# A change to a kernel

A Trainium2 kernel in raw Bass. Each change is traced through the code before it is run; then its result is given, and at the end why.

## The inputs

From the reference program:

~~~python
D_MODEL = 1024
BATCH = 1
SEQ = 256
DEPTH = 1
GRID_W = 64
HEAD_DIM = 64
N_HEADS_DIL = 8
N_HEADS_NA = 8
WIDTH_DIL = N_HEADS_DIL * HEAD_DIM
WIDTH_NA = N_HEADS_NA * HEAD_DIM
DIL_PATTERNS = ((128, 1), (512, 4), (2048, 16))
QUERY_BLOCK = 64
NA_ROWS_MAX = 8
NA_COLS = 16
T5_BUCKETS = 32
T5_MAX_DISTANCE = 1024
D_FF = 2816
CONV_WIDTH = 3
RMS_EPS = 1e-6
IN_SPLITS = (WIDTH_DIL, WIDTH_DIL, WIDTH_DIL, WIDTH_NA, WIDTH_NA, WIDTH_NA, D_MODEL, D_MODEL)
IN_COLS = sum(IN_SPLITS)
DEPTH_2 = 2
MOBA_HEADS = 8
MOBA_BLOCK = 256
MOBA_TOPK = 3
SB_HEADS = 8
MLA_HEADS = 8
MLA_Q_LORA = 256
MLA_KV_LORA = 128
MLA_NOPE = 64
MLA_ROPE = 32
MLA_V = 64
MLA_QK = MLA_NOPE + MLA_ROPE
ROPE_THETA = 500000.0
PARTIAL_ROT = HEAD_DIM // 4
Q_BLOCK = 128
N_BRANCH = 3
BRANCH_W = 512
N_SUB = 3
EPS = 1e-6
MOBA_W = MOBA_HEADS * HEAD_DIM
SB_W = SB_HEADS * HEAD_DIM
SPLIT_1 = 3 * MOBA_W
SPLIT_2 = SPLIT_1 + 3 * SB_W
SPLIT_3 = SPLIT_2 + MLA_Q_LORA
SPLIT_4 = SPLIT_3 + MLA_KV_LORA
def setup_inputs(seed=0):
    out = dict(first_inputs(seed))
    for name, value in second_inputs(seed + 1).items():
        if name != "x":
            out[name + "_2"] = value
    return out
def setup_inputs(seed=0):
    import zlib
    import numpy as np
    out = dict(_drawn_inputs(seed))
    spreads = {}
    factors = {'g_mix': 5.625, 'g_ffn': 3.05, 'conv_b': 5.983, 'mla_q_norm_2': 5.852}
    for name, (base, spread) in spreads.items():
        noise = np.random.default_rng([zlib.crc32(name.encode()), seed]).standard_normal(out[name].shape)
        drawn = base * np.exp(spread * noise) if base else spread * noise
        out[name] = __import__('jax').numpy.asarray(drawn.astype(out[name].dtype))
    for name, factor in factors.items():
        out[name] = (out[name] * factor).astype(out[name].dtype)
    return out
~~~

## The kernel

This version passes the check below. Parts that the changes do not touch are left out, as marked.

~~~python
from contextlib import ExitStack
import numpy as np
import concourse.bass as bass
from concourse import mybir
F32 = mybir.dt.float32
F32R = mybir.dt.float32r
ACT = mybir.ActivationFunctionType
ALU = mybir.AluOpType
P = 128
SEQ = 256
D = 1024
KT = D // P
HEADS = 8
HD = 64
D_FF = 2816
FT = D_FF // P
# ... lines 17 to 19 left out
LAYERS = 2
# ... lines 21 to 25 left out
CH = 16 * P
RAW = 3
SPLIT = 3
# ... lines 29 to 32 left out
IN_STEP = 56
# ... lines 34 to 52 left out
NAMES = chunk_names()
AT = {n: c for c, n in enumerate(NAMES)}
# ... lines 55 to 62 left out
for l, first in enumerate(OUT_OF):
# ... lines 64 to 66 left out
    slot, before, newest = [], [], {}
# ... lines 68 to 74 left out
SLOT, SLOT_BEFORE = weight_slots()
# ... lines 76 to 83 left out
TURNS = [u for u in UNITS if u != WIDE]
BANK = {u: i % 2 for i, u in enumerate(TURNS)}
# ... lines 86 to 89 left out
ADA_ONCE = 48
ADA_LAYER = 72
ADA_ALL = ADA_ONCE + LAYERS * ADA_LAYER
# ... lines 93 to 95 left out
    at = [-1] * ADA_START
# ... lines 97 to 114 left out
    at, out = 0, {}
# ... lines 116 to 123 left out
CCOL, NCCOL = columns(("ident", P), ("ones", P), ("causal", TRI))
# ... lines 125 to 131 left out
    def up(self, *labels, n=1):
        self.count += n
        for label in labels:
            self.seen[label] = self.count
        return self.sem, n
    def at(self, label):
        return self.sem, (1 if self.known is None else self.known[label])
def program(nc, d, known):
    with ExitStack() as ctx:
        def sb(name, shape, dt=F32, scope=ctx):
            return scope.enter_context(nc.sbuf_tensor(name, shape, dt))
        raw = sb("raw", [P, RAW, CH])
        sb("weight_shift", [P, 56])
        hi = [sb(f"hi{i}", [P, CH], F32R) for i in range(SPLIT)]
        lo = [sb(f"lo{i}", [P, CH], F32R) for i in range(SPLIT)]
# ... lines 147 to 156 stand in the diff
        work_all = sb("work", [P, 4, 2 * SEQ])
        work = [work_all[:, i, :] for i in range(4)]
        par = sb("par", [P, NPCOL])
        lpar = sb("lpar", [P, LAYERS, NLCOL])
# ... lines 161 to 174 left out
        with ExitStack() as scope:
            act_hi = sb("act_hi", [P, FT, SEQ], F32R, scope)
            act_lo = sb("act_lo", [P, FT, SEQ], F32R, scope)
# ... lines 178 to 201 left out
            bias = [sb(f"bias{i}", [P, 2 * SEQ], F32, scope) for i in range(3)]
        with ExitStack() as scope:
            ada_s = sb("ada_s", [P, ADA_START - NADA, D], F32, scope)
        with ExitStack() as scope:
# ... lines 206 to 211 stand in the diff
        nps = ctx.enter_context(nc.psum_tensor("nps", [P, 512], F32))
        rows = nc.dram_tensor("rows", (len(ROWS_OF), D), F32).ap()
        signals = {}
        def signal(name):
            signals[name] = Signal(ctx.enter_context(nc.semaphore(name)), name, known)
            return signals[name]
        s_cond_in, s_x_in, s_par_in, s_con_in = signal("cond_in"), signal("x_in"), signal("par_in"), signal("con_in")
        s_causal_in = signal("causal_in")
        s_bcon_in, s_lpar_in, s_dcon_in = signal("bcon_in"), signal("lpar_in"), signal("dcon_in")
# ... lines 221 to 227 left out
        s_mm, s_scored, s_turned, s_pv = signal("mm"), signal("scored"), signal("turned"), signal("pv")
        s_summed, s_across = signal("summed"), signal("across")
        s_hi, s_taken_a, s_silu = signal("hi"), signal("taken_a"), signal("silu")
        s_x_squared = signal("x_squared")
        s_squared, s_r, s_h_hi, s_part_a = signal("squared"), signal("r"), signal("h_hi"), signal("part_a")
        s_whole, s_act_hi = signal("whole"), signal("act_hi")
        s_exped, s_pt_copied, s_logged, s_w = signal("exped"), signal("pt_copied"), signal("logged"), signal("w")
        s_o_hi, s_gated, s_conved, s_lat_hi = signal("o_hi"), signal("gated"), signal("conved"), signal("lat_hi")
        s_tanh, s_merged_hi = signal("tanh"), signal("merged_hi")
        s_lo, s_taken_v, s_ada_used, s_mods = signal("lo"), signal("taken_v"), signal("ada_used"), signal("mods")
        s_maxed, s_normed, s_o_taken, s_sp, s_d = (signal("maxed"), signal("normed"), signal("o_taken"),
# ... lines 239 to 245 stand in the diff
        ident = con[:, CCOL["ident"]]
        ones = con[:, CCOL["ones"]]
        def two(ap):
            return ap.rearrange("p (a t) -> p a t", a=2)
# ... lines 250 to 293 left out
        turned_at = [pt[:], nps[:], att[:, 0, :], att[:, 1, :]]
        def turned_tile(t):
            return work[t // 2][:, t % 2 * SEQ:(t % 2 + 1) * SEQ]
        def across(t):
# ... lines 298 to 303 stand in the diff
            slot = ada_slot(h)
            return ada_w[slot][:] if slot < NADA else ada_s[:, slot - NADA, :]
        block = ctx.enter_context(nc.Block())
        @block.sync
        def _(eng):
            def load_chunk(c):
                if c >= RAW:
                    eng.wait_ge(*s_lo.at(c - RAW))
                eng.dma_start(raw[:, c % RAW, :], d["w"][c]).then_inc(*s_arrived[c % RAW].up(c, n=16))
            def load_ada(h):
                if h >= ADA_START:
                    eng.wait_ge(*s_ada_used.at(h - NADA if h >= ADA_START + NADA else h - ADA_START))
                eng.dma_start(ada_buffer(h), d["ada"][h]).then_inc(*s_ada_in[ada_slot(h)].up(h, n=16))
# ... lines 317 to 386 left out
        def _(eng):
            mm = nc.tensor.matmul
# ... lines 389 to 392 left out
            def free_bank(unit):
                if unit == WIDE:
                    return bank_of(unit)
                if unit in BEFORE:
                    before = BEFORE[unit]
                    eng.wait_ge(*(s_taken_v if taken_by_vector(before) else s_taken_a).at(before))
                return lin[:, BANK[unit], :]
            def fm(name):
                c = AT[name]
                eng.wait_ge(*s_lo.at(c))
                out = free_bank((c, 0))
                s = SLOT[c]
                for j in range(2):
                    for t in range(KT):
# ... lines 407 to 412 stand in the diff
                for i, name in enumerate(names):
                    c = AT[name]
                    eng.wait_ge(*s_lo.at(c))
                    out = free_bank((c, 0))
                    outs.append(out)
                    for t in (0, 2, 1, 3, 4, 5, 6, 7):
                        if i == 0:
                            eng.wait_ge(*(s_h_hi_v if t in (2, 3) else s_h_hi).at((tag, t)))
                        for j in range(2):
                            b = slice((j * KT + t) * P, (j * KT + t + 1) * P)
                            o = out[:, j * SEQ:(j + 1) * SEQ]
                            mm(o, hi[SLOT[c]][:, b], h_hi[:, t, :], start=t == 0 and j == 0, stop=False,
                               skip_group_check=True)
                            mm(o, lo[SLOT[c]][:, b], h_hi[:, t, :], start=False, stop=False, skip_group_check=True)
                for i, name in enumerate(names):
# ... lines 428 to 435 left out
                    ins.then_inc(*s_mm.up((c, 0), c))
            def fm_start(tag, one, two):
                outs = {}
                def first_part(name, tiles):
                    c = AT[name]
                    for t in tiles:
                        if name == one:
                            eng.wait_ge(*(s_h_hi_v if t in (2, 3, 6, 7) else s_h_hi).at((tag, t)))
                        for j in range(2):
                            b = slice((j * KT + t) * P, (j * KT + t + 1) * P)
                            o = outs[name][:, j * SEQ:(j + 1) * SEQ]
                            mm(o, hi[SLOT[c]][:, b], h_hi[:, t, :], start=t == 0 and j == 0, stop=False,
                               skip_group_check=True)
# ... lines 449 to 459 left out
                eng.wait_ge(*s_lo.at(AT[one]))
# ... lines 461 to 465 left out
                eng.wait_ge(*s_lo.at(AT[two]))
                outs[two] = free_bank((AT[two], 0))
                first_part(two, (0, 1, 2, 3, 4, 5, 6, 7))
                second_part(one, range(4, KT)).then_inc(*s_mm.up((AT[one], 0), AT[one]))
                second_part(two, range(KT)).then_inc(*s_mm.up((AT[two], 0), AT[two]))
            def tm(name):
                c = AT[name]
                eng.wait_ge(*s_lo.at(c))
# ... lines 474 to 480 left out
                ins.then_inc(*s_mm.up((c, 0), c))
            def branch(name):
# ... lines 483 to 487 left out
                eng.wait_ge(*s_lo.at(c))
                s = SLOT[c]
                for part in range(2):
# ... lines 491 to 496 left out
                    ins.then_inc(*s_mm.up((c, part), *([c] if part else [])))
            def latent_q(name):
                c = AT[name]
                eng.wait_ge(*s_lat_lo.at(name[0]))
                eng.wait_ge(*s_lo.at(c))
                s = SLOT[c]
                for part in range(3):
# ... lines 504 to 509 left out
                    ins.then_inc(*s_mm.up((c, part), *([c] if part == 2 else [])))
            def latent_kv(name):
                c = AT[name]
                eng.wait_ge(*s_lo.at(c))
                s = SLOT[c]
                for part in range(4):
# ... lines 516 to 525 left out
                    ins.then_inc(*s_mm.up((c, part), *([c] if part == 3 else [])))
# ... lines 527 to 577 left out
            def down(stage):
# ... lines 579 to 644 left out
            def turned(l, heads, s):
                kind, h = heads[s]
                w = work[s % 2]
                if kind == "sb":
                    eng.wait_ge(*s_sp.at((l, s)))
                    bank = score_bank(heads, s)
                    mm(bank[:, 0:SEQ], dcon[:, DCOL["neg_tri"]], w[:, 0:SEQ], start=False, stop=False,
                       skip_group_check=True)
                    mm(bank[:, P:SEQ], dcon[:, DCOL["neg_ones"]], w[:, SEQ:TRI], start=False, stop=True,
                       skip_group_check=True)
                    ins = mm(bank[:, SEQ:TRI], dcon[:, DCOL["neg_tri"]], w[:, SEQ:TRI], start=False, stop=True,
                             skip_group_check=True)
# ... lines 657 to 668 left out
            def values(l, heads, s):
# ... lines 670 to 672 left out
                if h % 4 == 0:
                    if kind == "mla":
                        eng.wait_ge(*s_taken_v.at((AT[f"{l}.ukv"], 3)))
# ... lines 676 to 681 left out
                for u in range(2):
                    for i in range(2):
# ... lines 684 to 688 left out
                        else:
                            ins = mm(out[:, q0:SEQ], v[:, 1, cols], w[:, SEQ:2 * SEQ - q0], start=False, stop=True,
                                     skip_group_check=True)
                ins.then_inc(*s_pv.up((l, s + 1)))
            def latent_sums(l):
# ... lines 694 to 697 left out
                mm(nps[:, SEQ:2 * SEQ], ones, sq[:, 2, :], start=True, stop=True).then_inc(*s_summed.up(l + ".lat"))
# ... lines 699 to 721 left out
            for k in range(2, FT):
                fm(f"o.up.{k}")
            down("o.down")
            for l in map(str, range(LAYERS)):
# ... lines 726 to 732 stand in the diff
                tm(f"{l}.moba.v0")
                fm(f"{l}.moba.q1")
                eng.wait_ge(*s_dcon_in.at("dcon"))
                mixing(l, MIX_HEADS, MIX_SLOTS, {11: lambda: latent_sums(l)})
                out_proj(l)
# ... lines 738 to 744 stand in the diff
            act = nc.scalar.activation
            def split(c):
                eng.wait_ge(*s_arrived[c % RAW].at(c))
                if SLOT_BEFORE[c] is not None:
                    eng.wait_ge(*s_mm.at(SLOT_BEFORE[c]))
                act(hi[SLOT[c]][:], raw[:, c % RAW, :], ACT.Copy).then_inc(*s_hi.up(c))
            def log_exp():
                nc.scalar.preload_act_table_set("natural_log_exp_and_others")
            def root(tag, a, total_at, rest):
                nc.scalar.drain()
                act(factor[:, a:a + 1], total[:, a, total_at:total_at + 1], ACT.Ln, bias=rest)
                nc.scalar.drain()
                act(factor[:, a:a + 1], factor[:, a:a + 1], ACT.Exp, scale=-0.5).then_inc(*s_r.up((tag, a)))
            def split_behind(name):
                for c in SPLIT_BEHIND.get(AT[name], []):
                    if SLOT_BEFORE[c] == AT[name]:
                        split(c)
            def squares(out, of, a, at):
                return act(out, of, ACT.Square, scale=D ** -0.5, accum_out=total[:, a, at:at + 1])
            def factor_of_first_half(tag, banks):
                eng.wait_ge(*s_mm.at((banks, 0)))
                squares(work[0], att[:, 0, :], 0, 0).then_inc(*s_squared.up((tag, 0)))
                eng.wait_ge(*s_z.at((tag, 0)))
                squares(work[1], att[:, 1, :], 0, 1)
                eng.wait_ge(*s_half_mean.at((tag, 0)))
                root(tag, 0, 1, total_of_half[:, 0:1])
            def square_second_half(tag, banks, n):
                eng.wait_ge(*s_mm.at((banks, 1, n)))
                squares(work[2 + n], att[:, 2 + n, :], 1, 1 - n).then_inc(*s_squared.up((tag, 1, n)))
            def factor_of_second_half(tag, banks):
                square_second_half(tag, banks, 0)
                eng.wait_ge(*s_half_mean.at((tag, 1)))
                root(tag, 1, 1, total_of_half[:, 1:2])
            def factor_of_x(tag, by, a):
# ... lines 779 to 788 left out
                eng.wait_ge(*s_half_mean.at((tag, "x")))
                root(tag, 1, 1, total_of_half[:, 2:3])
            def scaled_quarters(tag, buf):
                nc.scalar.drain()
# ... lines 793 to 806 left out
            def h_first(tag, shift, mods, g):
# ... lines 808 to 812 left out
                for t in (0, 1):
                    from_x(h_hi[:, t, :], t).then_inc(*s_h_hi.up((tag, t)))
                for t in (6, 7):
                    from_x(turned_tile(t), t)
                nc.scalar.drain()
                for t in (4, 5, 6, 7):
                    if t < 6:
                        eng.wait_ge(*s_scaled.at((tag, t)))
                    act(h_hi[:, t, :], turned_tile(t), ACT.Copy).then_inc(*s_h_hi.up((tag, t)))
# ... lines 822 to 838 left out
            def take(name):
# ... lines 840 to 843 left out
                eng.wait_ge(*s_mm.at((c, 0)))
# ... lines 845 to 870 left out
            def take_latent_q(l, part):
                c = AT[l + ".uq"]
                eng.wait_ge(*s_mm.at((c, part)))
                out = m_qr if part == 0 else m_qn[:, 2 * part - 2:2 * part, :]
                act(out, two(lin[:, BANK[(c, part)], :]), ACT.Copy, scale=-MLA_QK ** -0.5).then_inc(
                    *s_taken_a.up((c, part)))
            def take_latent_k(l, part):
                c = AT[l + ".ukv"]
                eng.wait_ge(*s_mm.at((c, part)))
                act(m_kn[:, 2 * part:2 * part + 2, :], two(lin[:, BANK[(c, part)], :]), ACT.Copy).then_inc(
                    *s_taken_a.up((c, part)))
            def exps(l, heads, s):
                kind, h = heads[s]
                w = work[s % 2]
                if kind == "sb":
# ... lines 886 to 889 left out
                    nc.scalar.drain()
                    act(w, w, ACT.Exp, scale=-1.0)
                    nc.scalar.drain()
# ... lines 893 to 900 left out
            def turned(l, heads, s):
# ... lines 902 to 906 left out
                else:
                    n = TRI if kind in ("moba", "mla") else 2 * SEQ
                    eng.wait_ge(*s_turned.at((l, s)))
                    act(w[:, 0:n], turn_bank(s)[:, 0:n], ACT.Copy).then_inc(*s_pt_copied.up((l, s)))
            def o_first(l, s):
                n = s // 2
                eng.wait_ge(*s_pv.at((l, s)))
                act(branch_tiles(l)[0][:, n, :], att[:, 2 + n % 2, 0:SEQ], ACT.Copy).then_inc(*s_o_hi.up((l, n)))
            def merged_first(l, g):
                buf = oa if l == "o" else rb
                eng.wait_ge(*s_merged.at((l, g)))
                act(m_hi[:, g:g + 2, :], buf[:, g:g + 2, :], ACT.Copy, scale=0.5).then_inc(*s_merged_hi.up((l, g)))
            def mixing(l, heads, before, slots, early, first, late):
                n = len(heads)
                last = 1 if l == "o" else 2
                for s in range(len(slots) + 1):
# ... lines 923 to 934 left out
                    if merging:
                        merged_first(l, 4 * int(name.split(".")[2]) + 2)
# ... lines 937 to 940 left out
                    for h in turned_in(heads, s):
                        turned(l, heads, h)
                    for h in valued_in(heads, s):
# ... lines 944 to 953 stand in the diff
            eng.wait_ge(*s_cond_in.at(0))
            act(cs[:], cs[:], ACT.Silu).then_inc(*s_silu.up(0))
            eng.wait_ge(*s_x_in.at("x"))
            eng.wait_ge(*s_eps_made.at("eps"))
            log_exp()
            for a in range(2):
                squares(att[:, 2:4, :], two(x[:, a, :]), a, 0)
                root("norm1", a, 0, eps[:, 0:1])
                nc.scalar.drain()
# ... lines 963 to 971 left out
            for n in ("q0", "k0"):
                take(f"o.dil.{n}")
                split_behind(f"o.dil.{n}")
            mixing("o", ONCE_HEADS, "dil.v0", ONCE_SLOTS, {}, {}, {})
            split(AT["o.out.3"])
            log_exp()
            for k in range(2):
                split_behind(f"o.out.{k}")
            norms("out", "o.out", "norm2", oa[:, 0:8, :])
# ... lines 981 to 989 stand in the diff
                for j in range(2):
                    at = PCOL["conv"].start + 8 * k + 4 * j
                    ins = act(work[k % 2][:, j * SEQ:(j + 1) * SEQ], bank_of((c, 0))[:, j * SEQ:(j + 1) * SEQ],
# ... lines 993 to 1006 stand in the diff
            factor_of_x("0.pre0", "norm3", 0)
            factor_of_x("norm3", "down", 1)
            factor_of_x("0.pre0", "norm3", 1)
            scaled_quarters("0.pre0", flat_f)
            for l in map(str, range(LAYERS)):
                h_first(l + ".pre0", ADA_ONCE + ADA_LAYER * int(l), l + ".0", 16 + 24 * int(l))
                split_behind("o.down.9" if l == "0" else "0.down2.9")
# ... lines 1014 to 1020 stand in the diff
                h_first(l + ".pre1", ADA_ONCE + ADA_LAYER * int(l) + 24, l + ".1", 16 + 24 * int(l) + 8)
                split_behind(f"{l}.down0.9")
                split_behind(f"{l}.down0.10")
                for n in ("q0", "k0", "v0"):
                    take(f"{l}.moba.{n}")
                    split_behind(f"{l}.moba.{n}")
                def square_q():
                    nc.scalar.drain()
                    act(lat_sq[:, 0:2, :], lat[:, 0:2, :], ACT.Square).then_inc(
                        *s_squared.up((l + ".lat", 0)))
                def square_kv():
                    nc.scalar.drain()
                    act(lat_sq[:, 2, :], lat[:, 2, :], ACT.Square).then_inc(
                        *s_squared.up((l + ".lat", 1)))
                def latent_r():
# ... lines 1036 to 1038 left out
                    nc.scalar.drain()
                    act(rs[:], rs[:], ACT.Exp, scale=-0.5).then_inc(*s_r.up(l + ".lat"))
                def latent_first():
                    eng.wait_ge(*s_lat.at(l))
                    act(lat_hi, lat[:, 0:3, :], ACT.Copy).then_inc(*s_lat_hi.up(l))
                def tanh_of(k):
                    out = gate_tiles(l, 2 * k, 2)
                    nc.scalar.drain()
# ... lines 1047 to 1056 left out
                split(AT[f"{l}.out.3"])
                log_exp()
                for k in range(2):
                    split_behind(f"{l}.out.{k}")
                norms(tag, l + ".out", l + ".pre2", rb[:, 0:8, :])
                h_first(l + ".pre2", ADA_ONCE + ADA_LAYER * int(l) + 48, l + ".2", 16 + 24 * int(l) + 16)
                split_behind(f"{l}.out.2")
# ... lines 1064 to 1070 stand in the diff
                    norms("0.post2", "0.down2", "1.pre0", flat_f)
                else:
                    factor_of_first_half("1.post2", "1.down2")
                    square_second_half("1.post2", "1.down2", 1)
                    factor_of_second_half("1.post2", "1.down2")
        @block.vector
        def _(eng):
            ve = nc.vector
            tt, ts, stt = ve.tensor_tensor, ve.tensor_scalar, ve.scalar_tensor_tensor
            ada_done = []
            def split(c):
                eng.wait_ge(*s_hi.at(c))
                tt(lo[SLOT[c]][:], raw[:, c % RAW, :], hi[SLOT[c]][:].bitcast(F32), ALU.subtract).then_inc(
                    *s_lo.up(c))
            def split_behind(name):
                for c in SPLIT_BEHIND.get(AT[name], []):
                    if SLOT_BEFORE[c] == AT[name]:
                        split(c)
# ... lines 1089 to 1095 left out
            def ada(c):
                for h in range(ADA_START, ADA_ALL):
                    if ADA_AT[h] == c + 2:
                        ada_one(h)
            def shift_and_gain(tag, a, b, g, out):
                assert a + 16 <= len(ada_done)
                ve.drain()
                tt(mod[:, a:a + 16], ada_out[:, a:a + 16], b, ALU.add)
                ve.drain()
                stt(out, mod[:, a + 8:a + 16], 1.0, g, ALU.add, ALU.mult).then_inc(*s_mods.up(tag))
                ve.drain()
            def start_gain(t0):
                assert len(ada_done) >= 8 + 2 * t0
                both = slice(0, 16)
                ve.drain()
                tt(two(mod[:, both])[:, :, t0:t0 + 4], two(ada_out[:, both])[:, :, t0:t0 + 4],
                   two(par[:, PCOL["b_ada"]][:, both])[:, :, t0:t0 + 4], ALU.add)
                ve.drain()
                stt(gain[:, t0:t0 + 4], mod[:, 8 + t0:12 + t0], 1.0, par[:, PCOL["g_mix"]][:, t0:t0 + 4], ALU.add,
                    ALU.mult).then_inc(*s_mods.up(("o.0", t0)))
                ve.drain()
            def h_start(tag, t0):
                for t in (t0 + 2, t0 + 3):
                    eng.wait_ge(*s_across.at((tag, t // 2)))
                    ts(h_hi[:, t, :], across(t), gain[:, t:t + 1], mod[:, t:t + 1], ALU.mult, ALU.add).then_inc(
                        *s_h_hi_v.up((tag, t)))
            def rest_of_start(tag, t0):
                for t in range(t0, t0 + 4):
                    eng.wait_ge(*s_whole.at((tag, t)))
                    tt(h_lo[:, t, :], turned_tile(t), h_hi[:, t, :].bitcast(F32), ALU.subtract).then_inc(
# ... lines 1126 to 1131 left out
            def layer_post(l, s):
                a = ADA_ONCE + ADA_LAYER * int(l) + 24 * s + 16
                assert a + 8 <= len(ada_done)
                ve.drain()
                tt(mod[:, a:a + 8], ada_out[:, a:a + 8], lpar[:, int(l), 24 * s + 16:24 * s + 24], ALU.add)
                ve.drain()
# ... lines 1138 to 1140 left out
                ve.drain()
                ts(out, out, 1.0 if s == 1 else 0.5, None, ALU.mult).then_inc(*s_mods.up(f"row {l}.post{s}"))
            def gate_of(a, tag):
                assert a + 8 <= len(ada_done)
                ve.drain()
                tt(mod[:, a:a + 8], ada_out[:, a:a + 8], par[:, PCOL["b_ada"]][:, a:a + 8], ALU.add).then_inc(
                    *s_mods.up("row " + tag))
            def modulated(tag, g):
# ... lines 1149 to 1155 left out
                for t in (2, 3):
                    from_x(h_hi[:, t, :], t).then_inc(*s_h_hi_v.up((tag, t)))
                for t in (4, 5):
                    from_x(turned_tile(t), t).then_inc(*s_scaled.up((tag, t)))
                for t in (4, 5, 6, 7, 0, 1, 2, 3):
# ... lines 1161 to 1164 left out
                    tt(h_lo[:, t, :], turned_tile(t), h_hi[:, t, :].bitcast(F32), ALU.subtract).then_inc(
                        *s_h.up((tag, t)))
            def half_of_result(tag, a):
                ts(total_of_half[:, a:a + 1], total[:, a, 0:1], EPS, None, ALU.add).then_inc(*s_half_mean.up((tag, a)))
            def half_of_x(tag):
                eng.wait_ge(*s_x_squared.at(tag))
                ts(total_of_half[:, 2:3], total[:, 1, 0:1], EPS, None, ALU.add).then_inc(*s_half_mean.up((tag, "x")))
            def times(tag, banks, buf, a, n):
# ... lines 1173 to 1181 left out
                else:
                    eng.wait_ge(*s_mm.at((banks, 1, n) if a else (banks, 0)))
# ... lines 1184 to 1186 left out
            def plus(tag, buf, a, normed):
                ve.drain()
# ... lines 1189 to 1198 left out
            def scaled_x(tag, buf, a):
                buf = by_token(buf)
                eng.wait_ge(*s_r.at((tag, a)))
                if a == 0:
                    ts(buf[:, 0, :], x[:, 0, :], factor[:, 0:1], None, ALU.mult).then_inc(*s_part_v.up((tag, 0)))
                    return
                for q in (1, 3):
                    part = slice(q * SEQ, (q + 1) * SEQ)
                    ts(buf[:, 1, part], x[:, 1, part], factor[:, 1:2], None, ALU.mult).then_inc(
# ... lines 1208 to 1224 left out
            def largest(l, heads, s):
# ... lines 1226 to 1229 left out
                for t in range(2):
                    if kind in ("dil", "na"):
                        cols, add = slice(t * SEQ, (t + 1) * SEQ), bias[s % 3]
                    else:
                        cols, add = slice(t * P, (2 * t + 1) * P), con[:, CCOL["causal"]]
# ... lines 1235 to 1241 left out
            def normed(l, heads, s):
# ... lines 1243 to 1247 left out
                ve.drain()
# ... lines 1249 to 1253 left out
            def softplus(l, heads, s):
# ... lines 1255 to 1257 left out
                ve.drain()
                diagonal = two(w[:])[:, :, 0:P]
                tt(diagonal, diagonal, over(dcon[:, DCOL["sb_mul"]], 2), ALU.mult).then_inc(*s_sp.up((l, s)))
            def log_weights(l, heads, s):
                eng.wait_ge(*s_turned.at((l, s)))
                tt(work[2 + s % 2][:, 0:TRI], score_bank(heads, s)[:, 0:TRI], dcon[:, DCOL["sb_add"]], ALU.add).then_inc(
                    *s_d.up((l, s)))
            def o_second(l, s):
# ... lines 1266 to 1268 left out
                tt(b_lo[:, n, :], att[:, 2 + n % 2, 0:SEQ], b_hi[:, n, :].bitcast(F32), ALU.subtract).then_inc(
                    *s_o_taken.up((l, n)))
            def merge(l, name, part, last):
# ... lines 1272 to 1277 left out
                eng.wait_ge(*s_mm.at((c, part)))
# ... lines 1279 to 1281 left out
                if n == 0:
                    stt(buf, g, 1.0, y, ALU.add, ALU.mult).then_inc(*s_taken_v.up((c, part)))
                else:
                    stt(g, g, 1.0, y, ALU.add, ALU.mult).then_inc(*s_taken_v.up((c, part)))
                    ve.drain()
# ... lines 1287 to 1289 left out
            def merged_second(l, at):
                buf = oa if l == "o" else rb
                eng.wait_ge(*s_merged_hi.at((l, at)))
                stt(m_lo[:, at:at + 2, :], buf[:, at:at + 2, :], 0.5, m_hi[:, at:at + 2, :].bitcast(F32), ALU.mult,
                    ALU.subtract).then_inc(*s_h.up((l + ".merged", at // 2)))
            def take_v(l):
                c = AT[l + ".ukv"]
                for u in range(2):
                    eng.wait_ge(*s_mm.at((c, 2 + u)))
                    ve.tensor_copy(m_v[:, u, :], lin[:, BANK[(c, 2 + u)], :]).then_inc(*s_taken_v.up((c, 2 + u)))
            def rotate_moba(l, n):
# ... lines 1301 to 1303 left out
                ve.drain()
                ve.stream_shuffle(turn_qk, dst, PARTNER_P)
                ve.drain()
                tt(turn_qk, turn_qk, over(dcon[:, DCOL["sin_p"]], 2), ALU.mult)
                tt(dst, dst, over(dcon[:, DCOL["cos_p"]], 2), ALU.mult)
                ve.drain()
                tt(dst, dst, turn_qk, ALU.add).then_inc(*s_rot.up((l, n)))
            def rotate_mla_k(l):
                eng.wait_ge(*s_taken_a.at((AT[f"{l}.lat.1"], 0)))
                ve.stream_shuffle(turn[:, 0, :], lat[:, 3, :], PARTNER_M)
                ve.drain()
                tt(turn[:, 0, :], turn[:, 0, :], dcon[:, DCOL["sin_m"]], ALU.mult)
                tt(lat[:, 3, :], lat[:, 3, :], dcon[:, DCOL["cos_m"]], ALU.mult)
                ve.drain()
                tt(m_kr, lat[:, 3, :], turn[:, 0, :], ALU.add).then_inc(*s_rot.up((l, "mla k")))
            def rotate_mla_q(l):
                eng.wait_ge(*s_taken_a.at((AT[f"{l}.uq"], 0)))
                ve.drain()
                ve.stream_shuffle(turn[:], m_qr, PARTNER_M)
                ve.drain()
                tt(turn[:], turn[:], over(dcon[:, DCOL["sin_m"]], 2), ALU.mult)
                tt(m_qr, m_qr, over(dcon[:, DCOL["cos_m"]], 2), ALU.mult)
                ve.drain()
                tt(m_qr, m_qr, turn[:], ALU.add).then_inc(*s_rot.up((l, "mla")))
            def latents(l):
# ... lines 1329 to 1334 left out
                ve.drain()
            def latents_second(l):
                eng.wait_ge(*s_lat_hi.at(l))
                tt(lat_lo, lat[:, 0:3, :], lat_hi.bitcast(F32), ALU.subtract).then_inc(*s_lat_lo.up(l))
            def mixing(l, heads, before, slots, extra):
                n = len(heads)
                last = 1 if l == "o" else 2
                for s in range(len(slots) + 1):
# ... lines 1343 to 1356 left out
                    split_behind(NAMES[c])
                    if s < n and heads[s][0] == "sb":
                        softplus(l, heads, s)
                    for f in extra.get(s, []):
                        f()
                    if s < n and heads[s][0] != "sb":
                        normed(l, heads, s)
# ... lines 1364 to 1383 stand in the diff
                for j in (1, 0):
                    at = PCOL["conv"].start + 8 * k + 4 * j
                    u = work[k % 2][:, j * SEQ:(j + 1) * SEQ]
                    p = bank_of((c, 0))[:, j * SEQ:(j + 1) * SEQ]
                    stt(u[:, 1:SEQ], p[:, 0:SEQ - 1], par[:, at:at + 1], u[:, 1:SEQ], ALU.mult, ALU.add)
                    ve.drain()
                    ins = stt(u[:, 0:SEQ - 1], p[:, 1:SEQ], par[:, at + 2:at + 3], u[:, 0:SEQ - 1], ALU.mult, ALU.add)
# ... lines 1391 to 1406 stand in the diff
                if i == 7:
                    eng.wait_ge(*s_par_in.at("par"))
                    start_gain(0)
                    h_start("norm1", 0)
                if i == 11:
                    split(0)
# ... lines 1413 to 1423 left out
            ve.drain()
# ... lines 1425 to 1427 left out
            ts(half_b[:], lpar[:, :, LCOL["b_gate"]], 0.5, None, ALU.mult).then_inc(*s_halved.up("0", "1"))
            for k in range(3):
                if k < 2:
                    split_behind(f"o.out.{k}")
                ada(AT[f"o.out.{k}"])
# ... lines 1433 to 1436 left out
            split_behind("o.out.2")
            split_behind("o.out.3")
            for k in range(FT):
# ... lines 1440 to 1446 stand in the diff
                if k == 0:
                    eng.wait_ge(*s_silu.at(1))
                ada(AT[f"o.down.{k}"])
            def final_norm(a):
                eng.wait_ge(*s_r.at(("norm3", a)))
                for half in range(1 + a):
                    part = slice(half * 512, half * 512 + D // (1 + a))
                    stt(x[:, a, part], x[:, a, part], factor[:, a:a + 1], last_row[:, part], ALU.mult, ALU.mult).then_inc(
                        *s_x.up(("norm3", a, half) if a else ("norm3", a)))
            eng.wait_ge(*s_last_in.at("g"))
            eng.wait_ge(*s_row_in.at("down"))
# ... lines 1458 to 1471 left out
            for l in map(str, range(LAYERS)):
                modulated(l + ".pre0", 16 + 24 * int(l))
                split_behind("o.down.9" if l == "0" else "0.down2.9")
# ... lines 1475 to 1480 stand in the diff
                    if k < FD - 2:
                        split_behind(NAMES[c])
                    ada(c)
                    if k == 4:
                        layer_gain(l, 1)
                into_norm(l + ".post0", l + ".down0", l + ".pre1", flat_f)
                modulated(l + ".pre1", 16 + 24 * int(l) + 8)
                split_behind(f"{l}.down0.9")
# ... lines 1489 to 1502 left out
                for k in range(3):
                    if k < 2:
                        split_behind(f"{l}.out.{k}")
                    ada(AT[f"{l}.out.{k}"])
                into_norm(l + ".post1", l + ".out", l + ".pre2", rb[:, 0:8, :])
                modulated(l + ".pre2", 16 + 24 * int(l) + 16)
                split_behind(f"{l}.out.2")
# ... lines 1510 to 1515 stand in the diff
                    if k < FD - 2:
                        split_behind(NAMES[c])
                    ada(c)
                    if l == "0" and k == 4:
                        layer_gain("1", 0)
                if l == "0":
                    into_norm("0.post2", "0.down2", "1.pre0", flat_f)
# ... lines 1523 to 1610 left out
def layouts(i):
# ... lines 1612 to 1639 left out
    ada = np.concatenate([row_chunks(i["w_ada"][0])] + [row_chunks(i["ada_w_2"][l]) for l in range(LAYERS)])
# ... lines 1641 to 1672 left out
~~~

## The check

Each version is built for the chip and then run in the instruction-level simulator with its race detector on. The run must end, and the outputs must be finite and agree with the reference within bounds. A version can fail by a data race, a semaphore race, a deadlock, NaN or inf, wrong values, a read of memory that it has not written, or a refusal by the build. The simulator fills memory that was never written with NaN and refuses most reads of bytes that still belong to an earlier tile.

## Change 1, to the kernel above

~~~diff
--- before.py
+++ after.py
@@ -147,10 +147,13 @@
         ada_w = [sb(f"ada_w{i}", [P, D]) for i in range(NADA)]
         x = sb("x", [P, 2, D])
         sb("h_shift", [P, 72])
-        h_parts = [sb("h_hi", [P, KT * SEQ + IN_STEP], F32R)]
+        with ExitStack() as place:
+            h_both = sb("h_both", [P, 2, KT * SEQ + IN_STEP + ADA_ALL + 1], F32R, place)
+        sb("h_hi_place", [P, KT * SEQ + IN_STEP], F32R)
         ada_out = sb("ada_out", [P, ADA_ALL])
         eps = sb("eps", [P, 1])
-        h_parts.append(sb("h_lo", [P, KT * SEQ + IN_STEP], F32R))
+        sb("h_lo_place", [P, KT * SEQ + IN_STEP], F32R)
+        h_parts = [h_both[:, i, 0:KT * SEQ + IN_STEP] for i in range(2)]
         sb("work_shift", [P, 16])
         h_hi, h_lo = (h[:, 0:KT * SEQ].rearrange("p (t n) -> p t n", t=KT) for h in h_parts)
         m_hi, m_lo = (h[:, IN_STEP:].rearrange("p (t n) -> p t n", t=KT) for h in h_parts)
@@ -206,6 +209,8 @@
             sb("under_fourth", [P, 56 * 256 + FOURTH_SHIFT], F32, scope)
             hi.append(sb("hi3", [P, CH], F32R, scope))
             lo.append(sb("lo3", [P, CH], F32R, scope))
+        with ExitStack() as place:
+            banks = place.enter_context(nc.psum_tensor("banks", [P, 8, 512], F32))
         lin = ctx.enter_context(nc.psum_tensor("lin", [P, 2, 512], F32))
         att = ctx.enter_context(nc.psum_tensor("att", [P, 4, 512], F32))
         pt = ctx.enter_context(nc.psum_tensor("pt", [P, 512], F32))
@@ -239,7 +244,7 @@
                                                    signal("sp"), signal("d"))
         s_part_v, s_h, s_x = signal("part_v"), signal("h"), signal("x_made")
         s_z, s_scaled, s_h_hi_v = signal("z"), signal("scaled"), signal("h_hi_v")
-        s_glu, s_half_mean = signal("glu"), signal("half_mean")
+        s_low, s_glu, s_half_mean = signal("low"), signal("glu"), signal("half_mean")
         s_act, s_taps, s_merged, s_rot, s_lat = (signal("act_made"), signal("taps"), signal("merged"), signal("rot"),
                                                  signal("lat_made"))
         s_lat_lo, s_halved = signal("lat_lo"), signal("halved")
@@ -298,6 +303,8 @@
             return turned_at[t // 2][:, t % 2 * SEQ:(t % 2 + 1) * SEQ]
         def bank_of(unit):
             return att[:, 2, :] if unit == WIDE else lin[:, BANK[unit], :]
+        def pair_of_banks(k):
+            return banks[:, 0:2, :] if k % 2 else banks[:, 6:8, :]
         def ada_slot(h):
             return h if h < ADA_START else (h - ADA_START) % NADA
         def ada_buffer(h):
@@ -407,6 +414,22 @@
                         b = slice((j * KT + t) * P, (j * KT + t + 1) * P)
                         ins = three(out[:, j * SEQ:(j + 1) * SEQ], hi[s][:, b], lo[s][:, b], h_hi[:, t, :],
                                     h_lo[:, t, :], t == 0, t == KT - 1)
+                ins.then_inc(*s_mm.up((c, 0), c))
+            def fm_apart(name):
+                c = AT[name]
+                eng.wait_ge(*s_lo.at(c))
+                k = int(name.split(".")[-1])
+                if k > 2:
+                    eng.wait_ge(*s_taken_v.at((c - 2, 0)))
+                s = SLOT[c]
+                for j in range(2):
+                    out = pair_of_banks(k)[:, j, :]
+                    for t in range(KT):
+                        b = slice((j * KT + t) * P, (j * KT + t + 1) * P)
+                        mm(two(out), hi[s][:, b], h_both[:, :, t * SEQ:(t + 1) * SEQ], start=t == 0, stop=False,
+                           skip_group_check=True)
+                        ins = mm(out[:, 0:SEQ], lo[s][:, b], h_hi[:, t, :], start=False, stop=t == KT - 1,
+                                 skip_group_check=True)
                 ins.then_inc(*s_mm.up((c, 0), c))
             def fm_first(tag, *names):
                 outs = []
@@ -726,7 +749,7 @@
                 into_h(l + ".pre0", flat_f, 8 if l == "0" else 5, 8 if l == "0" else 4)
                 fm_first(l + ".pre0", f"{l}.up0.0", f"{l}.up0.1")
                 for k in range(2, FT):
-                    fm(f"{l}.up0.{k}")
+                    fm_apart(f"{l}.up0.{k}")
                 down(l + ".down0")
                 into_h(l + ".pre1", flat_f, 5, 4)
                 fm_first(l + ".pre1", f"{l}.moba.q0", f"{l}.moba.k0")
@@ -738,7 +761,7 @@
                 into_h(l + ".pre2", rb[:, 0:8, :], 5, 4)
                 fm_first(l + ".pre2", f"{l}.up2.0", f"{l}.up2.1")
                 for k in range(2, FT):
-                    fm(f"{l}.up2.{k}")
+                    fm_apart(f"{l}.up2.{k}")
                 down(l + ".down2")
         @block.scalar
         def _(eng):
@@ -944,10 +967,26 @@
                         o_first(l, h + 1)
                     for f in late.get(s, []):
                         f()
+            def act_first(stage, k):
+                eng.wait_ge(*(s_taken_v.at((AT[f"{stage}.{k}"], 0)) if stage != "o.up" and k < 2 else
+                              s_glu.at((stage, k))))
+                act(act_hi[:, k, :], work[2 + k % 2][:, SEQ:2 * SEQ], ACT.Copy).then_inc(*s_act_hi.up((stage, k)))
             def silu_gate(stage, k):
                 c = AT[f"{stage}.{k}"]
-                eng.wait_ge(*s_mm.at((c, 0)))
-                act(work[2 + k % 2][:, 0:SEQ], lin[:, BANK[(c, 0)], 0:SEQ], ACT.Silu).then_inc(*s_gated.up((stage, k)))
+                w = work[2 + k % 2]
+                if k < 2:
+                    eng.wait_ge(*s_mm.at((c, 0)))
+                    act(w[:, 0:SEQ], lin[:, BANK[(c, 0)], 0:SEQ], ACT.Silu).then_inc(*s_gated.up((stage, k)))
+                    split_behind(NAMES[c])
+                else:
+                    eng.wait_ge(*s_mm.at((c, 0)))
+                    eng.wait_ge(*s_act.at((stage.replace("up", "down"), k - 2)))
+                    act(two(w), pair_of_banks(k)[:, :, SEQ:2 * SEQ], ACT.Copy).then_inc(*s_low.up((stage, k)))
+                    split_behind(NAMES[c])
+                    eng.wait_ge(*s_taken_v.at((c, 0)))
+                    act(w[:, 0:SEQ], w[:, 0:SEQ], ACT.Silu).then_inc(*s_gated.up((stage, k)))
+                if k:
+                    act_first(stage, k - 1)
             def down(stage):
                 for k in range(FD - 2):
                     split_behind(f"{stage}.{k}")
@@ -981,9 +1020,6 @@
             h_first("norm2", 24, "o.1", 8)
             split_behind("o.out.2")
             split_behind("o.out.3")
-            def act_first(k):
-                eng.wait_ge(*s_glu.at(k))
-                act(act_hi[:, k, :], work[2 + k % 2][:, SEQ:2 * SEQ], ACT.Copy).then_inc(*s_act_hi.up(k))
             for k in range(FT):
                 c = AT[f"o.up.{k}"]
                 eng.wait_ge(*s_mm.at((c, 0)))
@@ -993,14 +1029,14 @@
                               ACT.Identity, bias=par[:, at + 3:at + 4], scale=par[:, at + 1:at + 2])
                 ins.then_inc(*s_conved.up(k))
                 if k:
-                    act_first(k - 1)
+                    act_first("o.up", k - 1)
                 split_behind(NAMES[c])
                 eng.wait_ge(*s_taps.at(k))
                 act(work[2 + k % 2][:, 0:SEQ], work[k % 2][:, SEQ:2 * SEQ], ACT.Gelu_apprx_tanh).then_inc(
                     *s_gated.up(("o.up", k)))
             eng.wait_ge(*s_cond_b_in.at(1))
             act(cs[:], cs[:], ACT.Silu).then_inc(*s_silu.up(1))
-            act_first(FT - 1)
+            act_first("o.up", FT - 1)
             log_exp()
             down("o.down")
             factor_of_x("norm3", "down", 0)
@@ -1014,7 +1050,7 @@
                 split_behind("o.down.10" if l == "0" else "0.down2.10")
                 for k in range(FT):
                     silu_gate(l + ".up0", k)
-                    split_behind(f"{l}.up0.{k}")
+                act_first(l + ".up0", FT - 1)
                 log_exp()
                 down(l + ".down0")
                 norms(l + ".post0", l + ".down0", l + ".pre1", flat_f)
@@ -1064,7 +1100,7 @@
                 split_behind(f"{l}.out.3")
                 for k in range(FT):
                     silu_gate(l + ".up2", k)
-                    split_behind(f"{l}.up2.{k}")
+                act_first(l + ".up2", FT - 1)
                 log_exp()
                 down(l + ".down2")
                 if l == "0":
@@ -1364,20 +1400,30 @@
                     for h in valued_in(heads, s):
                         o_second(l, h + 1)
                     ada(c)
-            def second_of(k, stage, a):
-                ve.tensor_copy(act_hi[:, k, :], a)
-                ve.drain()
-                tt(act_lo[:, k, :], a, act_hi[:, k, :].bitcast(F32), ALU.subtract).then_inc(*s_act.up((stage, k)))
+            def act_second(stage, to, k):
+                eng.wait_ge(*s_act_hi.at((stage, k)))
+                tt(act_lo[:, k, :], work[2 + k % 2][:, SEQ:2 * SEQ], act_hi[:, k, :].bitcast(F32),
+                   ALU.subtract).then_inc(*s_act.up((to, k)))
             def swiglu(stage, to, k):
                 c = AT[f"{stage}.{k}"]
                 w = work[2 + k % 2]
+                if k < 2:
+                    eng.wait_ge(*s_gated.at((stage, k)))
+                    tt(w[:, SEQ:2 * SEQ], w[:, 0:SEQ], lin[:, BANK[(c, 0)], SEQ:2 * SEQ], ALU.mult).then_inc(
+                        *s_taken_v.up((c, 0)))
+                    split_behind(NAMES[c])
+                    if k:
+                        act_second(stage, to, k - 1)
+                    ada(c)
+                    return
+                eng.wait_ge(*s_low.at((stage, k)))
+                tt(two(w), two(w), pair_of_banks(k)[:, :, 0:SEQ], ALU.add).then_inc(
+                    *s_taken_v.up((c, 0)))
+                ada(c)
+                split_behind(NAMES[c])
                 eng.wait_ge(*s_gated.at((stage, k)))
-                tt(w[:, SEQ:2 * SEQ], w[:, 0:SEQ], lin[:, BANK[(c, 0)], SEQ:2 * SEQ], ALU.mult).then_inc(
-                    *s_taken_v.up((c, 0)))
-                split_behind(NAMES[c])
-                ve.drain()
-                second_of(k, to, w[:, SEQ:2 * SEQ])
-                ada(c)
+                tt(w[:, SEQ:2 * SEQ], w[:, 0:SEQ], w[:, SEQ:2 * SEQ], ALU.mult).then_inc(*s_glu.up((stage, k)))
+                act_second(stage, to, k - 1)
             def conv_glu(k):
                 c = AT[f"o.up.{k}"]
                 eng.wait_ge(*s_conved.at(k))
@@ -1391,16 +1437,12 @@
                     ins.then_inc(*(s_taps.up(k) if j else s_taken_v.up((c, 0))))
                 split_behind(NAMES[c])
                 if k:
-                    act_second(k - 1)
+                    act_second("o.up", "o.down", k - 1)
                 ve.drain()
                 eng.wait_ge(*s_gated.at(("o.up", k)))
                 w = work[2 + k % 2]
-                tt(w[:, SEQ:2 * SEQ], w[:, 0:SEQ], work[k % 2][:, 0:SEQ], ALU.mult).then_inc(*s_glu.up(k))
+                tt(w[:, SEQ:2 * SEQ], w[:, 0:SEQ], work[k % 2][:, 0:SEQ], ALU.mult).then_inc(*s_glu.up(("o.up", k)))
                 ada(c)
-            def act_second(k):
-                eng.wait_ge(*s_act_hi.at(k))
-                tt(act_lo[:, k, :], work[2 + k % 2][:, SEQ:2 * SEQ], act_hi[:, k, :].bitcast(F32),
-                   ALU.subtract).then_inc(*s_act.up(("o.down", k)))
             eng.wait_ge(*s_silu.at(0))
             for i, h in enumerate(START_ORDER):
                 ada_one(h)
@@ -1440,7 +1482,7 @@
                 conv_glu(k)
                 if k == 15:
                     gate_of(40, "down")
-            act_second(FT - 1)
+            act_second("o.up", "o.down", FT - 1)
             for k in range(FD - 1):
                 if k < FD - 2:
                     split_behind(f"o.down.{k}")
@@ -1475,6 +1517,7 @@
                 split_behind("o.down.10" if l == "0" else "0.down2.10")
                 for k in range(FT):
                     swiglu(l + ".up0", l + ".down0", k)
+                act_second(l + ".up0", l + ".down0", FT - 1)
                 layer_post(l, 0)
                 for k in range(FD - 1):
                     c = AT[f"{l}.down0.{k}"]
@@ -1510,6 +1553,7 @@
                 split_behind(f"{l}.out.3")
                 for k in range(FT):
                     swiglu(l + ".up2", l + ".down2", k)
+                act_second(l + ".up2", l + ".down2", FT - 1)
                 layer_post(l, 2)
                 for k in range(FD - 1):
                     c = AT[f"{l}.down2.{k}"]
~~~

### Trace

1. The diff, hunk by hunk.
- SBUF: `h_both` [P, 2, 2297] F32R in a closed scope, then `h_hi_place`, `ada_out`, `eps`, `h_lo_place` over it. `h_parts` are now slices of `h_both`.
- PSUM: `banks` [P, 8, 512] in a closed scope, then `lin`, `att`, `pt`, `nps`.
- New semaphore `s_low`, and helper `pair_of_banks` (odd k: banks 0-1, even k: banks 6-7).
- PE: `fm_apart` replaces `fm` for k = 2..21 in `up0` and `up2`.
- ScalarE: `act_first(stage, k)` is shared, `silu_gate` gets two forms, and tail calls are added.
- VectorE: `act_second(stage, to, k)` replaces `second_of`, `swiglu` is reordered, `conv_glu` gets new labels, and tail calls are added.

2. SBUF placement. Row length is 2048 + 56 + 192 + 1 = 2297 elements, with `ADA_ALL` = 48 + 144 = 192. Packed layout: `h_hi_place` 0..2103, `ada_out` 2104..2295, `eps` 2296, `h_lo_place` from 2297. Row 1 of `h_both` starts at 2297, so it matches. Could padding after the 4-byte `eps` break this? With 32-byte rounding, `h_lo_place` starts at byte 9216, while row 1 covers 9188..17603. The extra 28 bytes are padding and `eps` ends at 9188, so nothing live is hit. Row 1's unused tail is never addressed, since the slices stop at 2104. `m_hi` starts at 56 and has 2048 elements, ending at 2104. Every h write and read goes through `h_both`.

3. PSUM placement. `banks` takes all 8 banks. After its scope closes, `lin` = 0-1, `att` = 2-5, `pt` = 6, `nps` = 7, in printed order. `banks[:, 6:8, :]` is `pt` and `nps`; `banks[:, 0:2, :]` is `lin`.

4. Operands of `fm_apart`. The moving operand is [P, 2, 256] = 512 columns with step 2297, and the output `two(out)` is 512 fp32 in one bank. The Trainium skill's PSUM page limits a matmul output to one bank, which this meets. `start=t == 0` occurs once per j, each j has its own bank, and that first matmul writes all 512 columns. Later ones add. Columns 0..255 collect hi·h_hi + lo·h_hi; columns 256..511 collect hi·h_lo. `lo` lands only on the first half. The sum of halves is the three-product result. `two` here is the outer function; only `fm_start` shadows it.

5. First trips on PE. k = 0, 1 come from `fm_first` in the two `lin` banks. k = 2 writes banks 6 and 7 with only an `s_lo` wait. Can somebody still read `pt` or `nps`, which hold `across(0..3)`? The first part of `fm_first` waits for all h_hi tiles. Its second part needs h_lo, made by VectorE from `turned_tile(t)`, with `.then_inc(*s_h.up((tag, t)))`. The lines with the PE waits are left out, but the second part consumes h_lo exactly as the unchanged code did. Tiles 0..3 must have left PSUM before that subtraction. So the reads are over before k = 2.

6. k = 3 writes banks 0-1 and waits `s_taken_v` at (c-2, 0), the take of k = 1. VectorE takes k = 0 earlier in the same queue. Each of those waited for `s_gated`, so ScalarE's Silu reads of `lin` are over as well. k = 4 waits for take 2. That add follows `s_low` 2, so both PSUM readers of pair 6-7 are done. k = 21 waits for take 19. The c-2 index needs the up chunks to be consecutive; `chunk_names` is left out, and nothing printed contradicts it.

7. PSUM collisions. ScalarE copies columns 256..511 of a pair, then raises `s_low`; VectorE waits and reads columns 0..255 of the same banks. They are ordered. PE is meanwhile on the other pair. During k = 0 and 1 the engines use separate `lin` banks or are ordered by `s_gated`. VectorE's add has one PSUM input only, which the Trainium skill's PSUM page requires.

8. Work buffers. k = 2 uses `work[2]`, last used by k = 0. ScalarE waits `s_act` (down, 0), raised by `act_second` 0 inside `swiglu(1)`, after `act_hi` 0. The label `stage.replace("up", "down")` gives "0.down0" or "0.down2", equal to `to`. k = 3 waits `s_act` 1, raised at the end of `swiglu(2)`. k = 21 waits `s_act` 19, raised at the end of `swiglu(20)`.

9. Same-engine hazards. The skill's VectorE page warns that its DRAIN does not make read-after-write safe without a wait. In `swiglu(k>=2)` the add writes w and the multiply reads it. Between them stands `s_gated`, which ScalarE raises only after waiting `s_taken_v` of that add. The multiply then feeds `act_first` through `s_glu`, and `act_second` waits `s_act_hi`. The removed `ve.drain()` calls are replaced by these round trips. On ScalarE, the in-place Silu reads what VectorE wrote, after its wait. For k < 2, `act_first` waits `s_taken_v`, which is raised by the product itself.

10. Deadlock by hand. ScalarE k = 2: mm 2, s_act 0, low 2, split, taken 2, gated 2, act_hi 1. VectorE k = 2: low 2, taken 2, ada, split, gated 2, glu 2, act_hi 1, s_act 1. ScalarE's split comes before its wait on taken 2, and VectorE's split waits for a hi that is already issued. No cycle. At k = 1 ScalarE gives gated 1, split, act_hi 0; VectorE takes, splits, then waits act_hi 0. That is also consistent.

11. `ada(c)` now stands before `split_behind` for k >= 2. Could its load sit on the sync queue behind a chunk load that needs this split? Its rows have `ADA_AT[h] == c + 2`. A load near chunk c+2 needs lo of c-1, and the split behind c makes c+3 or c+4. That lo is not needed by a load around c+2. The sync loop is left out, so the exact place is unseen.

12. `act_hi` is now written by ScalarE. Its memory is shared with scoped tensors. Formerly VectorE wrote it after its multiply; now ScalarE writes after a semaphore from that multiply, so it inherits the order VectorE had. PE's down waits on `s_act`, which follows both halves.

13. Last trip. k = 21 leaves `lin`, k = 20 leaves banks 6-7. The tail `act_first` and `act_second` complete k = 21 before down finishes, and the next `into_h` and `fm_first` come after down on PE. A `BEFORE` entry naming another up chunk is covered by that wait. The semaphores in `swiglu` each have one incrementing engine.

14. Forecast. No fault follows from the printed lines. The riskiest new access is PE's unguarded write to banks 6-7 at k = 2, closed by the h_lo dependency of `fm_first`. The next is the `ada` order on hidden sync lines. A pass is expected.

Verdict before the run: it passes the check (chance of passing: 82 in 100).

### Result

The version passed the check. It also gave the right result on a Trainium2 chip.

## Why change 1 passed

A near version was refused by the build:

~~~text
AssertionError: tensor_tensor: in0 and in1 cannot both be in PSUM; an instruction reads at most one non-scalar input from PSUM (copy one to SBUF first)
  line 1706, in kernel: known = program(draft, tensors(draft, arrays), {})
  line 1106, in program: @block.vector
  line 1514, in _: swiglu(l + ".up0", l + ".down0", k)
  line 1415, in swiglu: tt(two(w), banks[:, b0:b0 + 7:6, 0:SEQ], banks[:, b0:b0 + 7:6, SEQ:2 * SEQ], ALU.add).then_inc(
~~~

From that version to this one (the hunks that bear on the fault; 2 others are left out):

~~~diff
--- before.py
+++ after.py
@@ -245,5 +245,5 @@
         s_part_v, s_h, s_x = signal("part_v"), signal("h"), signal("x_made")
         s_z, s_scaled, s_h_hi_v = signal("z"), signal("scaled"), signal("h_hi_v")
-        s_glu, s_half_mean = signal("glu"), signal("half_mean")
+        s_low, s_glu, s_half_mean = signal("low"), signal("glu"), signal("half_mean")
         s_act, s_taps, s_merged, s_rot, s_lat = (signal("act_made"), signal("taps"), signal("merged"), signal("rot"),
                                                  signal("lat_made"))
@@ -304,4 +304,6 @@
         def bank_of(unit):
             return att[:, 2, :] if unit == WIDE else lin[:, BANK[unit], :]
+        def pair_of_banks(k):
+            return banks[:, 0:2, :] if k % 2 else banks[:, 6:8, :]
         def ada_slot(h):
             return h if h < ADA_START else (h - ADA_START) % NADA
@@ -977,4 +980,7 @@
                     split_behind(NAMES[c])
                 else:
+                    eng.wait_ge(*s_mm.at((c, 0)))
+                    eng.wait_ge(*s_act.at((stage.replace("up", "down"), k - 2)))
+                    act(two(w), pair_of_banks(k)[:, :, SEQ:2 * SEQ], ACT.Copy).then_inc(*s_low.up((stage, k)))
                     split_behind(NAMES[c])
                     eng.wait_ge(*s_taken_v.at((c, 0)))
@@ -1412,6 +1417,6 @@
                     ada(c)
                     return
-                eng.wait_ge(*s_mm.at((c, 0)))
-                tt(two(w), banks[:, b0:b0 + 7:6, 0:SEQ], banks[:, b0:b0 + 7:6, SEQ:2 * SEQ], ALU.add).then_inc(
+                eng.wait_ge(*s_low.at((stage, k)))
+                tt(two(w), two(w), pair_of_banks(k)[:, :, 0:SEQ], ALU.add).then_inc(
                     *s_taken_v.up((c, 0)))
                 ada(c)
~~~

The place most easily broken is VectorE's sum of the two column halves. `fm_apart` leaves both halves in PSUM: the products with `h_hi` are in columns 0 to 255, and hi·h_lo is in columns 256 to 511. The near version added them in one instruction, with `banks[:, b0:b0 + 7:6, 0:SEQ]` and `banks[:, b0:b0 + 7:6, SEQ:2 * SEQ]` as the two inputs. The build refused it: "in0 and in1 cannot both be in PSUM".

The rule comes from the message. The PSUM page of the Trainium skill agrees, and adds that the chip would read the second input as zeros and report no error.

Here ScalarE first runs `act(two(w), pair_of_banks(k)[:, :, SEQ:2 * SEQ], ACT.Copy)` and raises `s_low`. VectorE waits for it and runs `tt(two(w), two(w), pair_of_banks(k)[:, :, 0:SEQ], ALU.add)`, which has one SBUF and one PSUM input.

That wait orders the write and read of `w`. It also keeps the two engines' accesses to the same banks apart. The wait for `s_act` of k - 2 protects the reused `work` buffer. `s_taken_v` then orders the in-place Silu after the add, and PE's reuse of the pair two chunks later.

The trace in hindsight. The forecast was right. Step 7 decided it: it saw that the add has a single PSUM input and that `s_low` orders the two readers of a bank. Steps 8 to 10 closed the buffer reuse and the cycle of waits. Step 5 rested on left-out waits in `fm_first`. Step 6 rested on consecutive chunk numbers, and step 11 on the hidden sync order and slot table. Step 2 tried a packed layout and a 32-byte rounding, because the allocator's rule is not printed. The pass shows that the run ends, with right values and no race reported in the simulator. The reported chip run also gave the right result.

To carry over. When a matmul result is split into column halves that an elementwise instruction must add, check that at most one tensor input of that instruction lies in PSUM. Check also that a semaphore wait or, where one engine does both, an explicit drain orders the copy of the other half before the add.
